# A change to a kernel

A Trainium2 kernel in Tile. Each change is traced through the code before it is run; then its result is given, and at the end why.

## The inputs

From the reference program:

~~~python
D_MODEL = 1024
BATCH = 1
SEQ = 512
DEPTH = 2
DEC_BATCH = 8
DEC_SEQ = 4
PAST_LEN = 4096
PAGE_SIZE = 128
N_RET_HEADS = 4
HD_QK = 128
HD_V = 256
D_RET_QK = N_RET_HEADS * HD_QK
D_RET_V = N_RET_HEADS * HD_V
D_CONV = 1024
CONV_W = 3
D_FF = 2816
CHUNK = 128
ROPE_BASE = 10000.0
NORM_EPS = 1e-6
N_NORMS = 6
IN_SIZES = (D_RET_QK, D_RET_QK, D_RET_V, D_RET_V, D_CONV, D_CONV, D_CONV, 2 * D_MODEL)
N_IN = sum(IN_SIZES)
kernel_name = "retention_shortconv_gated_hybrid_step"
_drawn_inputs = setup_inputs
def setup_inputs(seed: int = 0) -> dict:
    key = jax.random.key(seed)
    ks = jax.random.split(key, 16)
    f32 = jnp.float32
    def nrm(k, shape, scale):
        return jax.random.normal(k, shape, f32) * scale
    return {
        "x_prompt": nrm(ks[0], (BATCH, SEQ, D_MODEL), 1.0),
        "x_sample": nrm(ks[1], (DEC_BATCH, DEC_SEQ, D_MODEL), 1.0),
        "state_ret": nrm(ks[2], (DEPTH, DEC_BATCH, N_RET_HEADS, HD_QK, HD_V), 1.0),
        "state_conv": nrm(ks[3], (DEPTH, DEC_BATCH, CONV_W - 1, D_CONV), 0.5),
        "norms": 1.0 + nrm(ks[4], (DEPTH, N_NORMS, D_MODEL), 0.05),
        "w_ffn1_up": nrm(ks[5], (DEPTH, D_MODEL, 2 * D_FF), D_MODEL ** -0.5),
        "w_ffn1_down": nrm(ks[6], (DEPTH, D_FF, D_MODEL), D_FF ** -0.5),
        "w_in": nrm(ks[7], (DEPTH, D_MODEL, N_IN), D_MODEL ** -0.5),
        "conv_w": nrm(ks[8], (DEPTH, CONV_W, D_CONV), CONV_W ** -0.5),
        "w_ret_out": nrm(ks[9], (DEPTH, D_RET_V, D_MODEL), D_RET_V ** -0.5),
        "w_conv_out": nrm(ks[10], (DEPTH, D_CONV, D_MODEL), D_CONV ** -0.5),
        "w_o": nrm(ks[11], (DEPTH, D_MODEL, D_MODEL), D_MODEL ** -0.5),
        "w_ffn2_up": nrm(ks[12], (DEPTH, D_MODEL, 2 * D_FF), D_MODEL ** -0.5),
        "w_ffn2_down": nrm(ks[13], (DEPTH, D_FF, D_MODEL), D_FF ** -0.5),
    }
def setup_inputs(seed=0):
    import zlib
    import numpy as np
    out = dict(_drawn_inputs(seed))
    spreads = {}
    factors = {}
    for name, (base, spread) in spreads.items():
        noise = np.random.default_rng([zlib.crc32(name.encode()), seed]).standard_normal(out[name].shape)
        drawn = base * np.exp(spread * noise) if base else spread * noise
        out[name] = __import__('jax').numpy.asarray(drawn.astype(out[name].dtype))
    for name, factor in factors.items():
        out[name] = (out[name] * factor).astype(out[name].dtype)
    return out
~~~

## The kernel

This version passes the check below. Parts that the changes do not touch are left out, as marked.

~~~python
import math
from contextlib import ExitStack
import numpy as np
import concourse.bass as bass
import concourse.tile as tile
from concourse import mybir
F32 = mybir.dt.float32
F32R = mybir.dt.float32r
AF = mybir.ActivationFunctionType
ALU = mybir.AluOpType
DM = 1024
SEQ = 512
DEPTH = 2
NB = 8
TS = 4
NS = NB * TS
NT = SEQ + NS
HALF = NT // 2
PAST = 4096
NH = 4
DQK = 128
DV = 256
DFF = 2816
# ... lines 24 to 30 stand in the diff
C_ID, C_SEL = 2112, 2240
C_ZETA, C_ZS, C_MS, C_MB, C_NEG = 2368, 2372, 2388, 2516, 2524
# ... lines 33 to 41 stand in the diff
RSTD_AT = 5
WARM = 10
MM = 0.1157
# ... lines 45 to 57 left out
def constant_table():
    c = np.zeros((P, C_END), np.float32)
    half = DQK // 2
# ... lines 61 to 70 left out
    for h in range(NH):
        c[:, C_XI + h * P:C_XI + (h + 1) * P] = f32exp((idx + 1) * lg[h])[None, :]
        diff = idx[None, :] - idx[:, None]
        c[:, C_DM + h * P:C_DM + (h + 1) * P] = np.where(diff >= 0, f32exp(np.maximum(diff, 0) * lg[h]), 0)
        c[:, C_ZETA + h] = f32exp((P - 1 - idx) * lg[h])
        c[:, C_ZS + h * TS:C_ZS + (h + 1) * TS] = f32exp((TS - 1 - idx[:TS]) * lg[h])[None, :]
        row, col = np.arange(P) % NS, np.arange(NS)
        d = (col[None, :] % TS - row[:, None] % TS).astype(np.float32)
        same = (col[None, :] // TS == row[:, None] // TS) & (d >= 0)
        c[:, C_MS + h * NS:C_MS + (h + 1) * NS] = np.where(same, f32exp(np.maximum(d, 0) * lg[h]), 0)
    c[:, C_ID:C_ID + P] = np.eye(P)
# ... lines 82 to 84 left out
    for b in range(NB):
        c[:, C_MB + b] = (np.arange(P) % NS) // TS == b
    c[:, C_NEG] = -((np.arange(P) // NS) % 2)
    return c
# ... lines 89 to 94 stand in the diff
        self.cp = ctx.enter_context(tc.tile_pool(name="const", bufs=1))
        self.up = ctx.enter_context(tc.tile_pool(name="act", bufs=U_BUFS))
        self.tp = ctx.enter_context(tc.tile_pool(name="tmp", bufs=T_BUFS))
        self.wp = ctx.enter_context(tc.tile_pool(name="wts", bufs=1))
# ... lines 99 to 105 stand in the diff
    def name(self, s):
        self.uid += 1
        return f"{s}_{self.uid}"
    def u(self, s, dt=F32, shape=None):
# ... lines 110 to 149 stand in the diff
        xh, xl = mv
        for half, ps in banks:
            self.mm(ps, hi[:, ks], xh[:, self.hs(half)], k == 0, False)
            self.mm(ps, hi[:, ks], xl[:, self.hs(half)], False, False)
        for half, ps in banks:
            self.mm(ps, lo[:, ks], xh[:, self.hs(half)], False, k == nk - 1)
# ... lines 156 to 162 stand in the diff
        banks = [(0, self.ps()), (1, self.ps())]
        for k, m in enumerate(mv):
            self.step(i, k, len(mv), m, banks)
# ... lines 166 to 171 stand in the diff
        rest = j.evac(half, ps)
        if rest:
            rest()
    def tick(self, drain=False):
        while self.side and (drain or self.clock >= self.side[0][0]):
            self.side.pop(0)[1]()
    def square_sum(self, acc, half, src, f, later=None):
        nc = self.nc
        if f == 0:
            nc.scalar.activation(out=acc[:, self.hs(half)], in_=src, func=AF.Square)
            return
        q = self.t("sq")
        nc.scalar.activation(out=q, in_=src, func=AF.Square)
        a = acc[:, self.hs(half)]
        if f < KT - 1:
            nc.gpsimd.tensor_tensor(out=a, in0=a, in1=q, op=ALU.add)
            return
        def last():
            nc.vector.scalar_tensor_tensor(out=a, in0=q, scalar=EPS * DM / P, in1=a, op0=ALU.add, op1=ALU.add)
        if later is None:
            last()
        else:
            later.append(last)
    def urgent(self):
        return self.tc.high_priority(offset=URGENT)
    def parts(self, acc):
        hi, lo = self.t("ah", F32R), self.t("al", F32R)
# ... lines 199 to 201 left out
    def over_features(self, ps, terms, start=True, stop=True):
# ... lines 203 to 207 left out
    def rstd(self, terms, half, out, d, ps=None):
# ... lines 209 to 221 left out
    def gain(self, l, n, f):
        return self.par[:, (l * 6 + n) * KT + f:(l * 6 + n) * KT + f + 1]
    def ffn_jobs(self, ph):
        nc, a = self.nc, self.a
        l, n = ph["l"], ph["n"]
        up, down = a["w_up"], a["w_down"]
        jobs = []
        ph["y"] = {}
        for pi, (p0, p1) in enumerate(PARTS):
            hh = {}
            def pair(i, hh=hh):
                st = {}
                def mv():
                    return list(zip(ph["xh"], ph["xl"]))
                def ev_gate(half, ps):
                    g = st[half] = self.t("sg")
                    nc.vector.tensor_tensor(out=g, in0=ps[:, :HALF], in1=ph["r"][:, self.hs(half)], op=ALU.mult)
                    return lambda: nc.scalar.activation(out=g, in_=g, func=AF.Silu)
                def ev_up(half, ps):
                    if half == 0:
                        hh[i] = (self.u("hh", F32R), self.u("hl", F32R))
                    s = self.hs(half)
                    t = self.t("tu")
                    nc.vector.tensor_tensor(out=t, in0=ps[:, :HALF], in1=ph["r"][:, s], op=ALU.mult)
                    hi, lo = hh[i]
                    def rest():
                        nc.vector.tensor_tensor(out=t, in0=t, in1=st[half], op=ALU.mult)
                        nc.scalar.activation(out=hi[:, s], in_=t, func=AF.Copy)
# ... lines 250 to 257 stand in the diff
                    return [hh[i] for i in range(p0, p1)]
                def ev(half, ps):
                    s = self.hs(half)
                    if pi == 0:
                        if half == 0:
                            ph["y"][m] = self.u("y")
                        nc.scalar.activation(out=ph["y"][m][:, s], in_=ps[:, :HALF], func=AF.Copy)
                    else:
                        y = ph["y"][m][:, s]
                        nc.vector.tensor_tensor(out=y, in0=ps[:, :HALF], in1=y, op=ALU.add)
                        if last:
# ... lines 269 to 275 stand in the diff
        y, a = ph["y"][m][:, self.hs(half)], ph["yacc"][:, self.hs(half)]
        if ph.get("end") and half and m >= KT - 2:
            q = ph["sq"] = self.t("sq")
            self.nc.vector.tensor_tensor(out=q, in0=y, in1=y, op=ALU.mult)
            if m == KT - 2:
                self.nc.vector.scalar_tensor_tensor(out=a, in0=q, scalar=EPS * DM / P, in1=a, op0=ALU.add, op1=ALU.add)
            return
        later = ph.setdefault("last", []) if half else None
        self.square_sum(ph["yacc"], half, y, m, later)
    def mix_jobs(self, ph):
# ... lines 286 to 288 left out
        jobs = []
# ... lines 290 to 304 left out
        def head(h):
            st = {"h": h, "v": {}, "sg": {}}
# ... lines 307 to 315 left out
                def ev(half, ps):
                    if half == 0:
                        st["v"][e] = self.u("v")
                    s = self.hs(half)
                    nc.vector.tensor_tensor(out=st["v"][e][:, s], in0=ps[:, :HALF], in1=ph["r"][:, s], op=ALU.mult)
                return ev
            def ev_g(e):
                def ev(half, ps):
                    if half == 0:
                        st["sg"][e] = self.u("sg")
                    s = self.hs(half)
                    g = st["sg"][e][:, s]
                    nc.vector.tensor_tensor(out=g, in0=ps[:, :HALF], in1=ph["r"][:, s], op=ALU.mult)
                    nc.scalar.activation(out=g, in_=g, func=AF.Silu)
# ... lines 330 to 335 left out
        def conv(f):
            st = {}
# ... lines 338 to 340 left out
            def ev_xc(half, ps):
                if half == 0:
                    A = st["A"] = self.u("A")
                    S = st["S"] = self.tp.tile([P, NB, 6], F32, tag="as", bufs=2, name=self.name("as"))
                    nc.gpsimd.memset(A[:, 0:2], 0.0)
                    nc.gpsimd.tensor_copy(S[:, :, 0:2], ph["sc"][:, f])
                A, S = st["A"], st["S"]
# ... lines 348 to 382 left out
        def out_pair(m, wi, wo, hl, last):
            st = {}
# ... lines 385 to 421 left out
            def ev(half, ps):
                if half == 0:
                    ph["y"][m] = self.u("y")
                nc.scalar.activation(out=ph["y"][m][:, self.hs(half)], in_=ps[:, :HALF], func=AF.Copy)
                self.y_stats(ph, m, half)
# ... lines 427 to 431 left out
        first = len(jobs)
        for f in range(3):
            jobs += conv(f)
        jobs[first].before = square_r
        first = len(jobs)
        for m in range(KT):
            jobs += out_pair(m, I_GR, a["w_ret_out"], rhl, False)
        jobs[first].before = ready_ret
        first = len(jobs)
        for f in range(3, KT):
            jobs += conv(f)
        jobs[first].before = ready_conv
        jobs[-1].after = out_states
        for m in range(KT):
            jobs += out_pair(m, I_GC, a["w_conv_out"], bzhl, True)
        jobs[-1].before = ready_merged
        jobs += [wo(m) for m in range(KT)]
        return jobs
# ... lines 450 to 463 stand in the diff
        q, k, v, sg = st["q"], st["k"], st["v"], st["sg"]
        ident = self.c(C_ID, P)
        gam4 = float(self.g_sample[h])
        gamc = float(self.g_chunk[h])
        S = slice(SEQ, NT)
# ... lines 469 to 478 stand in the diff
        nc.vector.tensor_copy(k4[:, :, 0], kb)
        nc.vector.tensor_tensor(out=k4[:, :, 1], in0=kb, in1=k4[:, :, 0].bitcast(F32), op=ALU.subtract)
        for e in range(2):
            v4 = stk[:, 128 * (e + 1):128 * (e + 2)].rearrange("p (g i t) -> p g i t", i=2, g=2)
            vb = v[e][:, S].unsqueeze(1).to_broadcast([P, 2, NS])
            nc.vector.tensor_copy(v4[:, 0], vb)
            nc.vector.tensor_tensor(out=v4[:, 1], in0=vb, in1=v4[:, 0].bitcast(F32), op=ALU.subtract)
# ... lines 486 to 492 stand in the diff
        def load_state(g):
            s0 = d["s0", g] = self.u("s0", F32, [P, 2, DV])
            nc.gpsimd.dma_start(out=s0, in_=a["state_ret"][l, 2 * g:2 * g + 2, h].rearrange("b d e -> d b e"))
        def split_state(g):
            hi, lo = d["hl", g] = self.u("s0h", F32R, [P, 2, DV]), self.u("s0l", F32R, [P, 2, DV])
            nc.scalar.activation(out=hi, in_=d["s0", g], func=AF.Copy)
            nc.vector.tensor_tensor(out=lo, in0=d["s0", g], in1=hi.bitcast(F32), op=ALU.subtract)
        load_state(0)
        load_state(1)
        def s_transposes():
            ps = self.misc()
            for i in range(3):
                nc.tensor.transpose(ps[:, i * P:(i + 1) * P], stk[:, i * P:(i + 1) * P].bitcast(F32), ident)
            self.clock += 0.33
# ... lines 507 to 527 left out
        def s_group(g):
            px, py = self.misc(), self.misc()
            hi, lo = d.pop(("hl", g))
# ... lines 531 to 564 left out
        def p_tv(i):
            ps = self.misc()
            for c in range(2):
                for e in range(2):
                    at = (2 * i + c) * P
                    nc.tensor.transpose(ps[:, (2 * c + e) * P:(2 * c + e + 1) * P], v[e][:, at:at + P], ident)
            self.clock += 0.44
            d["vn", i] = self.u("vn")
            nc.scalar.activation(out=d["vn", i][:, :SEQ], in_=ps, func=AF.Copy)
        def p_scores():
            ps = self.misc()
            for c in range(4):
                cs = slice(c * P, (c + 1) * P)
                nc.tensor.matmul(out=ps[:, cs], lhsT=k[:, cs], rhs=q[:, cs], start=True, stop=True)
            self.clock += 0.87
# ... lines 580 to 590 stand in the diff
        def state(c):
            return d["S", (c - 1) // 2][:, ((c - 1) % 2) * DV:((c - 1) % 2 + 1) * DV]
        def p_states(i):
            ps = self.misc()
# ... lines 595 to 597 left out
            self.clock += 0.87
            d["S", i] = self.u("S")
# ... lines 600 to 615 left out
                    nc.tensor.matmul(out=ps[:, cs], lhsT=state(c)[:, e * P:(e + 1) * P], rhs=d["qx"][:, cs],
                                     start=False, stop=True)
# ... lines 618 to 632 left out
            nc.vector.scalar_tensor_tensor(out=d["acc"], in0=q1, scalar=EPS * DV / P, in1=d["acc"],
                                           op0=ALU.add, op1=ALU.add)
# ... lines 635 to 645 left out
        at = self.clock + (4.0 if h == 0 else 0.0)
# ... lines 647 to 651 left out
        self.side.sort(key=lambda task: task[0])
    def run_part(self, i, half, ps, k0=0, k1=KT):
        mv = self.jobs[i].mv()
        for k in range(k0, min(k1, len(mv))):
            self.step(i, k, len(mv), mv[k], [(half, ps)])
    def gpost(self, ph, f):
        at = (ph["l"] * 3 + ph["pre"] // 2) * KT + f
        return self.gp[:, at:at + 1]
    def pre_tiles(self, nxt):
        nxt["acc"], nxt["r"] = self.u("acc"), self.u("r")
        nxt["xh"] = [self.u("xh", F32R) for _ in range(KT)]
# ... lines 663 to 677 stand in the diff
        step = STEP if nxt else 0.8
        def scale(f):
            t = ts[f] = self.t("yg")
# ... lines 681 to 687 stand in the diff
        for f in range(KT):
            t = at + step * f
            ev(t, lambda f=f: scale(f))
            ev(t + step + 0.4, lambda f=f: add(f))
            if nxt is not None:
# ... lines 693 to 695 left out
    def finish(self, ev, ph, d):
        nc, s = self.nc, self.hs(1)
        ts = {}
        ps = self.misc()
        def gain(f):
            t = ts[f] = self.t("yg")
            nc.scalar.activation(out=t, in_=ph["y"][f][:, s], func=AF.Copy, scale=self.gpost(ph, f))
        def norm():
            self.over_features(ps, [ph["sq"]], start=False)
            self.rstd(None, 1, ph["ry"], DM, ps)
# ... lines 706 to 715 stand in the diff
            ev(0.2 if f == KT - 1 else 0.06 - d * max(0, 2 - f), lambda f=f: gain(f))
        ev(0.3, norm)
        for eng, tiles, cost in ((V, (0, 1, 2, 6, 7), 0.7), (G, (3, 4, 5), 1.45)):
            for n, f in enumerate(tiles):
                ev(1.0 + cost * n, lambda f=f, eng=eng: mult(f, eng))
                ev(1.0 + cost * (n + 1) + 0.01, lambda f=f, eng=eng: add(f, V if f == 5 else eng))
# ... lines 722 to 734 stand in the diff
        for n in range(3, HEAD):
            ev(at + n * d, lambda n=n: part(n))
        return banks
    def boundary(self, ph, nxt, i):
# ... lines 739 to 749 stand in the diff
            banks[n, half] = self.ps()
            self.run_part(i + n, half, banks[n, half], 0, RSTD_AT if (n, half) == (0, 1) else KT)
        def between():
            self.rstd([ph["yacc"][:, self.hs(0)]], 0, ph["ry"], DM)
            self.run_part(i, 1, banks[0, 1], RSTD_AT)
        for half in range(2):
            at = -d * TAIL * (2 - half)
            for n in range(TAIL):
                ev(at + d * n, lambda n=n, half=half: part(n, half))
                ev(at + d * (n + 1) + 0.1, lambda n=n, half=half: self.evac(self.jobs[i + n], half, banks[n, half]))
# ... lines 760 to 765 stand in the diff
        else:
            ev(LAST_B, lambda: ph["last"].pop()())
            ev(ONES_B, lambda: self.rstd([ph["yacc"][:, self.hs(1)]], 1, ph["ry"], DM))
            self.chain(ev, CHAIN_B, ph, nxt, 1)
            V, G = nc.vector, nc.gpsimd
            self.head_script(ev, nxt, i + TAIL)
            for hi, lo, eng in ((tb + d + 0.9, tb + d + 1.9, G), (tb + 2 * d + 0.9, tb + 2 * d + 1.9, G),
                                (tb + 3 * d + 2, 3.0, V), (tb + 4 * d + 2, 7.0, V), (6.0, 7.0, G), (20.0, 21.0, G)):
                self.later_prep(ev, hi, lo, eng)
        self.play(script)
        if nxt is not None:
            self.head_rest(nxt, i + TAIL)
    def play(self, script):
        E = mybir.EngineType
# ... lines 780 to 788 stand in the diff
        d = KT * 3 * MM
        if nxt["kind"] == "mix":
            self.mix_start(nxt)
        banks, out = [], [{}, {}]
        banks.append(self.head_part(ev, 0.0, nxt, i0, 0))
        def copy(n, half):
            t = out[half][n] = self.t("out")
            nc.scalar.activation(out=t, in_=banks[half][n][:, :HALF], func=AF.Copy)
        todo = []
        def rest(half):
            first = (3, 4) if nxt["kind"] == "mix" else ()
            for n in (*first, *(n for n in range(HEAD) if n not in first)):
                if n == 0 and first:
                    self.mix_tables(nxt, half)
                todo.append(self.jobs[i0 + n].evac(half, out[half].get(n, banks[half][n])))
            if half == 1:
                for fn in todo:
                    if fn:
                        fn()
        ev(ones_a * d + 0.5, lambda: self.rstd([nxt["acc"][:, self.hs(0)]], 0, nxt["r"], DM))
        banks.append(self.head_part(ev, HEAD * d, nxt, i0, 1))
        ev((HEAD + 3) * d + 0.5, lambda: self.rstd([nxt["acc"][:, self.hs(1)]], 1, nxt["r"], DM))
        for half in range(2):
            for n in range(3):
                ev((HEAD * half + 3) * d + 0.1 + 0.3 * n, lambda n=n, half=half: copy(n, half))
        ev((ones_a + 2) * d + 2.5, lambda: rest(0))
# ... lines 815 to 820 stand in the diff
        def ev(t, fn):
# ... lines 822 to 837 stand in the diff
        for n in range(3):
            load_w(n, 0)
        load_x(2, 4, A)
        load_x(4, 8, A)
# ... lines 842 to 848 stand in the diff
        def w_lo(n, g):
            ks = slice(512 * g, 512 * g + 512)
            nc.vector.tensor_tensor(out=hl[n][1][:, ks], in0=raw[n][:, ks], in1=hl[n][0][:, ks].bitcast(F32),
                                    op=ALU.subtract)
# ... lines 853 to 859 left out
        for fn in (lambda: x(0, 0), lambda: w(0, 0), lambda: w(1, 0), lambda: w(2, 0), lambda: x(1, 0), lambda: x(2, 0),
# ... lines 861 to 878 left out
        def sums():
            for n in range(KT):
                self.pre_sum(ph, n, 1, later)
        later = []
        ev(-1.0, more)
        ev(KT * 9 * MM + 1.0, sums)
        ev(KT * 3 * MM * HEAD + 3.0, lambda: later[0]())
        self.head_script(ev, ph, 0, HEAD)
        for hi, lo in ((18.0, 19.0), (20.0, 21.0)):
# ... lines 888 to 894 stand in the diff
                src = self.par[:, (l * 6 + 2 * n + 1) * KT:(l * 6 + 2 * n + 2) * KT]
                nc.vector.tensor_scalar(out=self.gp[:, (l * 3 + n) * KT:(l * 3 + n + 1) * KT], in0=src, scalar1=s,
                                        scalar2=None, op0=ALU.mult)
    def trunk(self):
        nc, a = self.nc, self.a
# ... lines 900 to 912 stand in the diff
        nc.gpsimd.tensor_copy(self.ones_r, self.ones)
        nc.gpsimd.memset(self.qm.bitcast(F32), 0.0)
        nc.gpsimd.memset(self.l1.bitcast(F32), 0.0)
        warm = self.misc()
        for _ in range(WARM):
            nc.tensor.matmul(out=warm[:, :P], lhsT=self.ones, rhs=self.ones, start=True, stop=True)
        phases, starts = [], []
        for l in range(DEPTH):
            phases += [dict(kind="ffn", l=l, n=0, pre=0), dict(kind="mix", l=l, pre=2), dict(kind="ffn", l=l, n=1, pre=4)]
        phases[-1]["end"] = True
        for ph in phases:
# ... lines 924 to 929 stand in the diff
            for i in range(starts[n] + HEAD, i1 - TAIL):
                self.run(i)
            self.boundary(ph, phases[n + 1] if n + 1 < len(phases) else None, i1 - TAIL)
def build(nc, dram):
    with tile.TileContext(nc) as tc, ExitStack() as ctx:
        t = Trunk(ctx, tc, dram)
# ... lines 936 to 942 left out
def kernel(**inputs):
# ... lines 944 to 969 left out
    dram = {n: nc.dram_tensor("in_" + n, v.shape, F32, kind="ExternalInput").ap() for n, v in arrays.items()}
    for n, s in outs.items():
        dram[n] = nc.dram_tensor("out_" + n, s, F32, kind="ExternalOutput").ap()
# ... lines 973 to 985 left out
~~~

## The check

Each version is built for the chip and then run in the instruction-level simulator with its race detector on. The run must end, and the outputs must be finite and agree with the reference within bounds. A version can fail by a data race, a semaphore race, a deadlock, NaN or inf, wrong values, a read of memory that it has not written, or a refusal by the build. The simulator fills memory that was never written with NaN and refuses most reads of bytes that still belong to an earlier tile. Tile gives a tile its slot at its first write; tiles of one tag take their slots in the order in which the code first writes them, while other ready work may be reordered; a deadlock over slots is found when the kernel is built. The race detector takes semaphore waits and drains, with what follows from them, as order. Queue order serves between TensorE's matmuls and transposes, except in the row-tile case below; on another engine it does not order a compute instruction's write after an earlier compute instruction's read, whatever the distance. It also counts as data races, when nothing orders them, two engines on one PSUM bank and 32-partition quadrant, reads included; two matmuls from different row tiles of one tiling mode into one bank and quadrant; and two Pool instructions in which different Q7 cores both read or both write the same 16 partitions, the cores being counted from each operand's start partition. A wait on an engine's compute instruction covers its earlier compute instructions. Most reads of SBUF or PSUM bytes last written under another tensor's name are refused, padding included.

## Change 1, to the kernel above

~~~diff
--- before.py
+++ after.py
@@ -24,7 +24,9 @@
 P = 128
 KT = DM // P
 FT = DFF // P
-PARTS = [(0, 8), (8, 15), (15, 22)]
+PARTS = [(0, 5), (5, 10), (10, 15), (15, 22)]
+PLAIN_PARTS = 1
+BUILD_AT = (6, 9, 11, 13)
 EPS = 1e-6
 QK_SCALE = DQK ** -0.5
 C_COS, C_SIN, C_XI, C_DM = 0, 544, 1088, 1600
@@ -33,9 +35,9 @@
 C_END = 2528
 I_Q, I_K, I_V, I_G, I_BG, I_CG, I_XC, I_GR, I_GC = 0, 4, 8, 16, 24, 32, 40, 48, 56
 RAW_BUFS = 3
-HL_BUFS = 6
+HL_BUFS = 5
 LOOK = 4
-U_BUFS = 47
+U_BUFS = 54
 T_BUFS = 12
 TAIL = 5
 HEAD = 5
@@ -89,6 +91,9 @@
 class Job:
     def __init__(self, w, mv, evac, before=None, after=None):
         self.w, self.mv, self.evac, self.before, self.after = w, mv, evac, before, after
+class Pair:
+    def __init__(self, w1, w2, ops, first, rest, after=None):
+        self.w1, self.w2, self.ops, self.first, self.rest, self.after = w1, w2, ops, first, rest, after
 class Trunk:
     def __init__(self, ctx, tc, a):
         self.tc, self.nc, self.a = tc, tc.nc, a
@@ -99,7 +104,14 @@
         self.pp = ctx.enter_context(tc.tile_pool(name="psum", bufs=1, space=bass.MemoryType.PSUM))
         self.uid = 0
         self.jobs = []
-        self.n_loaded = self.n_prepped = 0
+        self.banks = self.pp.tile([P, 8 * 512], F32, tag="banks", name="banks")
+        self.dp = ctx.enter_context(tc.tile_pool(name="dram", bufs=1, space=bass.MemoryType.DRAM))
+        self.xd = self.dp.tile([KT, P, NT], F32, tag="xd", name="xd")
+        self.turn = {"mm": 0, "misc": 0, "x": 0, "yz": 0}
+        self.of_mix(False)
+        self.steps, self.loads = [], []
+        self.n_loaded = self.n_stepped = self.n_freed = 0
+        self.last_step, self.load_of = {}, {}
         self.raw, self.hl = {}, {}
         self.side = []
         self.clock = 0.0
@@ -110,40 +122,108 @@
         return self.up.tile(shape or [P, NT], dt, tag="u", name=self.name(s))
     def t(self, s, dt=F32):
         return self.tp.tile([P, HALF], dt, tag="t", name=self.name(s))
+    def of_mix(self, mix):
+        self.sets = {"mm": (0, 1, 2, 3), "misc": (4, 5, 6, 7)} if mix else {
+            "mm": (0, 1, 2, 3, 4, 5), "misc": (6, 7), "x": (0, 1), "yz": (2, 4)}
+    def bank(self, kind, n=1):
+        which = self.sets[kind]
+        b = which[self.turn[kind] % len(which)]
+        self.turn[kind] += 1
+        return self.banks[:, 512 * b:512 * (b + n)]
     def ps(self):
-        return self.pp.tile([P, 512], F32, tag="mm", bufs=4, name=self.name("mm"))
+        return self.bank("mm")
     def misc(self):
-        return self.pp.tile([P, 512], F32, tag="misc", bufs=4, name=self.name("misc"))
+        return self.bank("misc")
     def c(self, at, n, rows=P):
-        return self.const[:rows, at:at + n]
+        return self.const[:rows, at - C_ID:at - C_ID + n]
     def hs(self, half):
         return slice(half * HALF, (half + 1) * HALF)
+    def plan(self):
+        for i, j in enumerate(self.jobs):
+            if isinstance(j, Pair):
+                a, b = self.to_load(j.w1), self.to_load(j.w2)
+                self.steps += [(i, fn) for fn in self.pair_steps(i, a, b)]
+            else:
+                self.load_of[i] = a = self.to_load(j.w)
+                self.steps.append((i, lambda i=i, a=a: self.prep_hi(i, a)(self.nc.vector)))
+            self.last_step[i] = len(self.steps)
+    def to_load(self, w):
+        self.loads.append(w)
+        return len(self.loads) - 1
     def load(self, upto):
-        while self.n_loaded < min(upto, len(self.jobs)):
-            w = self.jobs[self.n_loaded].w
+        while self.n_loaded < min(upto, len(self.loads)):
+            w = self.loads[self.n_loaded]
             n = w.shape[1]
             r = self.wp.tile([P, 1024], F32, tag="raw", bufs=RAW_BUFS, name=self.name("raw"))
             self.nc.sync.dma_start(out=r[:, :n], in_=w)
             self.raw[self.n_loaded] = (r, n)
             self.n_loaded += 1
-    def prep_hi(self):
-        i = self.n_prepped
-        self.load(i + 1)
-        r, n = self.raw.pop(i)
-        hi = self.wp.tile([P, 1024], F32R, tag="whi", bufs=HL_BUFS, name=self.name("whi"))
-        lo = self.wp.tile([P, 1024], F32R, tag="wlo", bufs=HL_BUFS, name=self.name("wlo"))
+    def loaded(self, a):
+        self.load(a + 1)
+        return self.raw[a]
+    def freed(self, a):
+        del self.raw[a]
+        self.n_freed += 1
+        self.load(self.n_freed + RAW_BUFS)
+    def parts_of_weights(self, n=1024, tag="w", bufs=HL_BUFS):
+        return [self.wp.tile([P, n], F32R, tag=tag + x, bufs=bufs, name=self.name(tag + x)) for x in ("hi", "lo")]
+    def prep_hi(self, i, a):
+        r, n = self.loaded(a)
+        hi, lo = self.parts_of_weights()
         self.nc.scalar.activation(out=hi[:, :n], in_=r[:, :n], func=AF.Copy)
         self.hl[i] = (hi, lo)
-        self.n_prepped += 1
         def prep_lo(eng):
             eng.tensor_tensor(out=lo[:, :n], in0=r[:, :n], in1=hi[:, :n].bitcast(F32), op=ALU.subtract)
-            self.load(i + 1 + RAW_BUFS)
+            self.freed(a)
         return prep_lo
+    def cut(self, hl, r):
+        hi, lo = hl
+        self.nc.scalar.activation(out=hi, in_=r, func=AF.Copy)
+        self.nc.vector.tensor_tensor(out=lo, in0=r, in1=hi.bitcast(F32), op=ALU.subtract)
+        return hl
+    def pair_steps(self, i, a, b):
+        nc, d = self.nc, {}
+        hl = self.hl[i] = {}
+        H = slice(0, 512), slice(512, 1024)
+        def s_a():
+            hl["A"] = self.cut(self.parts_of_weights(), self.loaded(a)[0])
+        def s_13():
+            ra, rb = self.loaded(a)[0], self.loaded(b)[0]
+            s = d["13"] = self.wp.tile([P, 1024], F32, tag="sums", bufs=2, name=self.name("s13"))
+            nc.vector.tensor_tensor(out=s[:, H[0]], in0=ra[:, H[0]], in1=rb[:, H[0]], op=ALU.add)
+            nc.vector.tensor_tensor(out=s[:, H[1]], in0=rb[:, H[0]], in1=rb[:, H[1]], op=ALU.add)
+        def s_24():
+            ra, s1 = self.raw[a][0], d["13"][:, H[1]]
+            s = d["24"] = self.wp.tile([P, 1024], F32, tag="sums", bufs=2, name=self.name("s24"))
+            nc.vector.tensor_tensor(out=s[:, H[0]], in0=s1, in1=ra[:, H[0]], op=ALU.add)
+            nc.vector.tensor_tensor(out=s[:, H[1]], in0=s[:, H[0]], in1=ra[:, H[1]], op=ALU.add)
+            self.freed(a)
+        def c_24():
+            hl["24"] = self.cut(self.parts_of_weights(), d.pop("24"))
+        def c_13():
+            hl["13"] = self.cut(self.parts_of_weights(), d.pop("13"))
+        def c_22():
+            hl["22"] = self.cut(self.parts_of_weights(512, "v", 1), self.raw[b][0][:, H[1]])
+            self.freed(b)
+        return [s_a, s_13, s_24, c_24, c_13, c_22]
+    def step_on(self, n):
+        while n > 0 and self.n_stepped < len(self.steps):
+            i, fn = self.steps[self.n_stepped]
+            self.n_stepped += 1
+            fn()
+            n -= 1
     def prep(self, upto):
-        while self.n_prepped < min(upto, len(self.jobs)):
-            self.prep_hi()(self.nc.vector)
-    def mm(self, ps, w, x, start, stop):
-        self.nc.tensor.matmul(out=ps[:, :HALF], lhsT=w, rhs=x, start=start, stop=stop)
+        if upto > 0:
+            self.step_on(self.last_step[min(upto, len(self.jobs)) - 1] - self.n_stepped)
+    def prep_plain(self, upto, plain):
+        while self.n_stepped < len(self.steps) and self.steps[self.n_stepped][0] < upto:
+            pair = isinstance(self.jobs[self.steps[self.n_stepped][0]], Pair)
+            if pair and plain == 0:
+                return
+            plain -= pair
+            self.step_on(1)
+    def mm(self, ps, w, x, start, stop, again=False):
+        self.nc.tensor.matmul(out=ps[:, :HALF], lhsT=w, rhs=x, start=start, stop=stop, skip_group_check=again)
     def step(self, i, k, nk, mv, banks):
         hi, lo = self.hl[i]
         ks = slice(k * P, (k + 1) * P)
@@ -156,7 +236,11 @@
         self.clock += 3 * len(banks) * 0.1157
     def run(self, i):
         j = self.jobs[i]
-        self.prep(i + 1 + LOOK)
+        if isinstance(j, Pair):
+            self.run_pair(i, j)
+            return
+        self.prep(i + 1)
+        self.prep_plain(i + 1 + LOOK, 2)
         if j.before:
             j.before()
         mv = j.mv()
@@ -166,6 +250,45 @@
             self.tick()
         for half, ps in banks:
             self.evac(j, half, ps)
+        if j.after:
+            j.after()
+    def run_pair(self, i, j):
+        nc = self.nc
+        self.prep(i + 1)
+        hl, ops = self.hl[i], j.ops()
+        X, YZ = self.bank("x"), self.bank("yz", 2)
+        Y, Z = YZ[:, :512], YZ[:, 512:]
+        yz = YZ.rearrange("p (b t) -> p b t", b=2)[:, :, :HALF]
+        st = self.tp.tile([P, 3, HALF], F32, tag="st", bufs=2, name=self.name("st"))
+        V = nc.vector
+        def product(w, at, o, ps, start):
+            hi, lo = hl[w]
+            for k in range(KT // 2):
+                ks = slice(at + k * P, at + (k + 1) * P)
+                xh, xl = ops[o][k]
+                self.mm(ps, hi[:, ks], xh, start and k == 0, False, not start)
+                self.mm(ps, hi[:, ks], xl, False, False, not start)
+                self.mm(ps, lo[:, ks], xh, False, k == KT // 2 - 1, not start)
+        product("A", 0, "B11", X, True)
+        nc.scalar.activation(out=st[:, 0], in_=X[:, :HALF], func=AF.Copy)
+        self.step_on(1)
+        product("24", 0, "T2", Y, True)
+        product("13", 512, "T1", Z, True)
+        V.tensor_tensor(out=st[:, 1:3], in0=yz, in1=st[:, 0:1].to_broadcast([P, 2, HALF]), op=ALU.add)
+        self.step_on(1)
+        product("A", 512, "B21", X, False)
+        j.first(X[:, :HALF])
+        self.step_on(1)
+        product("13", 0, "T3", Y, False)
+        V.tensor_tensor(out=st[:, 2], in0=Y[:, :HALF], in1=st[:, 2], op=ALU.add)
+        self.step_on(1)
+        product("24", 512, "B22", Z, False)
+        self.step_on(1)
+        product("22", 0, "T4", Y, False)
+        V.tensor_tensor(out=st[:, 0:2], in0=yz, in1=st[:, 0:2], op=ALU.add)
+        j.rest(st)
+        self.step_on(1)
+        self.clock += 84 * MM
         if j.after:
             j.after()
     def evac(self, j, half, ps):
@@ -250,8 +373,23 @@
                         nc.vector.tensor_tensor(out=lo[:, s], in0=t, in1=hi[:, s].bitcast(F32), op=ALU.subtract)
                     return rest
                 return [Job(up[l, n, i], mv, ev_gate), Job(up[l, n, FT + i], mv, ev_up)]
+            def fast(i, hh=hh):
+                st = {}
+                def first(c11):
+                    st["g"] = self.u("g")
+                    nc.scalar.activation(out=st["g"][:, :HALF], in_=c11, func=AF.Silu)
+                def rest(c):
+                    g = st.pop("g")
+                    hi, lo = hh[i] = (self.u("hh", F32R), self.u("hl", F32R))
+                    nc.scalar.activation(out=g[:, HALF:], in_=c[:, 1], func=AF.Silu)
+                    g2 = g.rearrange("p (b t) -> p b t", b=2)
+                    nc.vector.scalar_tensor_tensor(out=g2, in0=c[:, 0:3:2], scalar=-1.0, in1=g2,
+                                                   op0=ALU.mult, op1=ALU.mult)
+                    nc.scalar.activation(out=hi, in_=g, func=AF.Copy)
+                    nc.vector.tensor_tensor(out=lo, in0=g, in1=hi.bitcast(F32), op=ALU.subtract)
+                return [Pair(up[l, n, i], up[l, n, FT + i], lambda: ph["ops"], first, rest)]
             for i in range(p0, p1):
-                jobs += pair(i)
+                jobs += pair(i) if pi < PLAIN_PARTS else fast(i)
             def dn(m, pi=pi, p0=p0, p1=p1, hh=hh):
                 last = pi == len(PARTS) - 1
                 def mv():
@@ -269,7 +407,40 @@
                             self.y_stats(ph, m, half)
                 return Job(down[l, n, m, :, p0 * P:p1 * P], mv, ev)
             jobs += [dn(m) for m in range(KT)]
+        ph["ops"] = {o: [None] * (KT // 2) for o in ("B11", "B21", "B22", "T1", "T2", "T3", "T4")}
+        for k, at in enumerate(BUILD_AT):
+            jobs[at].after = lambda k=k: self.build_ops(ph, k)
         return jobs
+    def build_ops(self, ph, k):
+        nc, V, l = self.nc, self.nc.vector, ph["l"]
+        A, B = self.hs(0), self.hs(1)
+        n = []
+        for f in (k, k + KT // 2):
+            t = self.u("n")
+            V.scalar_tensor_tensor(out=t, in0=self.x[f], scalar=self.gain(l, ph["pre"], f), in1=ph["r"],
+                                   op0=ALU.mult, op1=ALU.mult)
+            n.append(t)
+            self.spill(f)
+        n1, n2 = n
+        b11 = self.u("b11", F32R)
+        nc.scalar.activation(out=b11[:, A], in_=n1[:, A], func=AF.Copy)
+        V.tensor_tensor(out=b11[:, B], in0=n1[:, A], in1=b11[:, A].bitcast(F32), op=ALU.subtract)
+        t13, t24 = self.u("t13"), self.u("t24")
+        V.tensor_tensor(out=t13[:, A], in0=n1[:, A], in1=n1[:, B], op=ALU.subtract)
+        V.tensor_tensor(out=t13[:, B], in0=n2[:, B], in1=n1[:, B], op=ALU.subtract)
+        V.scalar_tensor_tensor(out=t24[:, A], in0=t13[:, A], scalar=-1.0, in1=n2[:, B], op0=ALU.mult, op1=ALU.subtract)
+        V.scalar_tensor_tensor(out=t24[:, B], in0=t24[:, A], scalar=-1.0, in1=n2[:, A], op0=ALU.mult, op1=ALU.subtract)
+        b2, p13, p24 = [self.cut((self.u("oh", F32R), self.u("ol", F32R)), t) for t in (n2, t13, t24)]
+        for o, hl, s in (("B21", b2, A), ("B22", b2, B), ("T1", p13, A), ("T3", p13, B), ("T2", p24, A), ("T4", p24, B)):
+            ph["ops"][o][k] = (hl[0][:, s], hl[1][:, s])
+        ph["ops"]["B11"][k] = (b11[:, A], b11[:, B])
+    def spill(self, f):
+        if self.x_changed:
+            self.nc.gpsimd.dma_start(out=self.xd[f], in_=self.x[f])
+    def fill(self):
+        self.x = [self.u("x") for _ in range(KT)]
+        for f in range(KT):
+            self.nc.gpsimd.dma_start(out=self.x[f], in_=self.xd[f] if self.x_changed else self.a["x"][f])
     def y_stats(self, ph, m, half):
         if m == 0 and half == 0:
             ph["yacc"] = self.u("yacc")
@@ -450,14 +621,17 @@
     def mix_start(self, ph):
         nc, l = self.nc, ph["l"]
         ph["cosr"], ph["sinr"] = self.u("cosr"), self.u("sinr")
+        ph["xi"], ph["dm"] = self.u("xi"), self.u("dm")
+        for t, at, n in (("cosr", C_COS, NT), ("sinr", C_SIN, NT), ("xi", C_XI, SEQ), ("dm", C_DM, SEQ)):
+            nc.gpsimd.dma_start(out=ph[t][:, :n], in_=self.a["consts"][:, at:at + n])
         ph["sc"] = self.tp.tile([P, KT, NB, 2], F32, tag="sc", bufs=1, name=self.name("sc"))
         ph["cs"] = self.tp.tile([P, KT, 18], F32, tag="cs", bufs=1, name=self.name("cs"))
         nc.gpsimd.dma_start(out=ph["sc"], in_=self.a["state_conv"][l])
     def mix_tables(self, ph, half):
         nc, s = self.nc, self.hs(half)
         r = ph["r"][:, s]
-        nc.vector.tensor_tensor(out=ph["cosr"][:, s], in0=r, in1=self.c(C_COS, NT)[:, s], op=ALU.mult)
-        nc.vector.tensor_tensor(out=ph["sinr"][:, s], in0=r, in1=self.c(C_SIN, NT)[:, s], op=ALU.mult)
+        for t in (ph["cosr"][:, s], ph["sinr"][:, s]):
+            nc.vector.tensor_tensor(out=t, in0=r, in1=t, op=ALU.mult)
     def retention(self, ph, st):
         nc, a = self.nc, self.a
         h, l = st["h"], ph["l"]
@@ -469,10 +643,11 @@
         d = {}
         def bj(ap):
             return ap.rearrange("p (b j) -> p b j", j=TS)
-        def every_b(at):
-            return self.c(at, TS).unsqueeze(1).to_broadcast([P, NB, TS])
+        def every_b(ap):
+            return ap.unsqueeze(1).to_broadcast([P, NB, TS])
+        xi, dm = ph["xi"][:, h * P:(h + 1) * P], ph["dm"][:, h * P:(h + 1) * P]
         kz, qx = self.tp.tile([P, NS], F32, tag="s", bufs=4, name=self.name("kz")), None
-        nc.vector.tensor_tensor(out=bj(kz), in0=bj(k[:, S]), in1=every_b(C_ZS + h * TS), op=ALU.mult)
+        nc.vector.tensor_tensor(out=bj(kz), in0=bj(k[:, S]), in1=every_b(self.c(C_ZS + h * TS, TS)), op=ALU.mult)
         stk = self.u("stk", F32R)
         k4 = stk[:, 0:128].rearrange("p (i g t) -> p i g t", i=2, g=2)
         kb = kz.unsqueeze(1).to_broadcast([P, 2, NS])
@@ -486,7 +661,7 @@
         kr = self.u("kr")
         nc.vector.tensor_copy(kr[:, 0:128].rearrange("p (i t) -> p i t", i=4), k[:, S].unsqueeze(1).to_broadcast([P, 4, NS]))
         qx = self.tp.tile([P, NS], F32, tag="s", bufs=4, name=self.name("qx"))
-        nc.vector.tensor_tensor(out=bj(qx), in0=bj(q[:, S]), in1=every_b(C_XI + h * P), op=ALU.mult)
+        nc.vector.tensor_tensor(out=bj(qx), in0=bj(q[:, S]), in1=every_b(xi[:, :TS]), op=ALU.mult)
         qm = self.qm.rearrange("p (b c) -> p b c", c=P + TS)
         nc.vector.tensor_copy(qm[:, :, 0:TS], bj(qx))
         nc.vector.tensor_tensor(out=qm[:, :, NS:NS + TS], in0=bj(qx), in1=qm[:, :, 0:TS].bitcast(F32), op=ALU.subtract)
@@ -580,11 +755,11 @@
             d["sc"] = self.u("scm")
             nc.vector.tensor_tensor(out=d["sc"][:, :SEQ].rearrange("p (c i) -> p c i", c=4),
                                     in0=ps.rearrange("p (c i) -> p c i", c=4),
-                                    in1=self.c(C_DM + h * P, P).unsqueeze(1).to_broadcast([P, 4, P]), op=ALU.mult)
+                                    in1=dm.unsqueeze(1).to_broadcast([P, 4, P]), op=ALU.mult)
             d["qx"] = self.u("qxi")
             nc.vector.tensor_tensor(out=d["qx"][:, :SEQ].rearrange("p (c i) -> p c i", c=4),
                                     in0=q[:, :SEQ].rearrange("p (c i) -> p c i", c=4),
-                                    in1=self.c(C_XI + h * P, P).unsqueeze(1).to_broadcast([P, 4, P]), op=ALU.mult)
+                                    in1=xi.unsqueeze(1).to_broadcast([P, 4, P]), op=ALU.mult)
         def vn(c, e0, e1):
             at = (c % 2) * DV
             return d["vn", c // 2][:, at + e0:at + e1]
@@ -663,15 +838,15 @@
         nxt["xl"] = [self.u("xl", F32R) for _ in range(KT)]
     def pre_hi(self, nxt, f, half):
         s = self.hs(half)
-        self.nc.scalar.activation(out=nxt["xh"][f][:, s], in_=self.x[:, f, s], func=AF.Copy,
+        self.nc.scalar.activation(out=nxt["xh"][f][:, s], in_=self.x[f][:, s], func=AF.Copy,
                                   scale=self.gain(nxt["l"], nxt["pre"], f))
     def pre_lo(self, nxt, f, half):
         s = self.hs(half)
         self.nc.vector.scalar_tensor_tensor(
-            out=nxt["xl"][f][:, s], in0=self.x[:, f, s], scalar=self.gain(nxt["l"], nxt["pre"], f),
+            out=nxt["xl"][f][:, s], in0=self.x[f][:, s], scalar=self.gain(nxt["l"], nxt["pre"], f),
             in1=nxt["xh"][f][:, s].bitcast(F32), op0=ALU.mult, op1=ALU.subtract)
     def pre_sum(self, nxt, f, half, later=None):
-        self.square_sum(nxt["acc"], half, self.x[:, f, self.hs(half)], f, later)
+        self.square_sum(nxt["acc"], half, self.x[f][:, self.hs(half)], f, later)
     def chain(self, ev, at, ph, nxt, half):
         nc, s = self.nc, self.hs(half)
         ts = {}
@@ -681,7 +856,7 @@
             nc.vector.scalar_tensor_tensor(out=t, in0=ph["y"][f][:, s], scalar=self.gpost(ph, f), in1=ph["ry"][:, s],
                                            op0=ALU.mult, op1=ALU.mult)
         def add(f):
-            x = self.x[:, f, s]
+            x = self.x[f][:, s]
             nc.vector.tensor_tensor(out=x, in0=x, in1=ts.pop(f), op=ALU.add)
             if nxt is None:
                 nc.sync.dma_start(out=self.a["y"][f, :, s], in_=x)
@@ -706,10 +881,11 @@
         def mult(f, eng):
             eng.tensor_tensor(out=ts[f], in0=ts[f], in1=ph["ry"][:, s], op=ALU.mult)
         def add(f, eng):
-            x = self.x[:, f, s]
+            x = self.x[f][:, s]
             eng.tensor_tensor(out=x, in0=x, in1=ts[f], op=ALU.add)
         def store(f0, f1):
-            nc.sync.dma_start(out=self.a["y"][f0:f1, :, s].rearrange("f p t -> p f t"), in_=self.x[:, f0:f1, s])
+            for f in range(f0, f1):
+                nc.sync.dma_start(out=self.a["y"][f, :, s], in_=self.x[f][:, s])
         V, G = nc.vector, nc.gpsimd
         ev(0.05, lambda: self.over_features(ps, [ph["yacc"][:, s]], stop=False))
         for f in range(KT):
@@ -722,13 +898,15 @@
         for f0, f1, at in ((0, 2, 2.5), (2, 3, 3.2), (3, 5, 4.2), (5, 8, 6.0)):
             ev(at, lambda f0=f0, f1=f1: store(f0, f1))
     def head_part(self, ev, at, nxt, i0, half):
-        banks = [self.ps() for _ in range(3)]
+        banks = []
         d = KT * 3 * MM
         def step(k):
+            if not banks:
+                banks.extend(self.ps() for _ in range(3))
             for n in range(3):
                 self.step(i0 + n, k, KT, (nxt["xh"][k], nxt["xl"][k]), [(half, banks[n])])
         def part(n):
-            banks.append(self.misc() if n == 4 else self.ps())
+            banks.append(self.misc() if n == 4 and nxt["kind"] == "mix" else self.ps())
             self.run_part(i0 + n, half, banks[n])
         for k in range(KT):
             ev(at + k * d / KT * 3, lambda k=k: step(k))
@@ -739,11 +917,13 @@
         nc, script = self.nc, []
         def ev(t, fn):
             script.append((t, len(script), fn))
+        self.fill()
+        self.x_changed = True
         mvs = [self.jobs[i + n].mv() for n in range(TAIL)]
         d = len(mvs[0]) * 3 * MM
         tb = -d * TAIL
         banks = {}
-        self.prep(i + HL_BUFS)
+        self.prep(i + TAIL)
         self.tc.keep_in_program_order(nc.scalar.preload_act_table(AF.Abs_reciprocal_sqrt))
         ph["ry"] = self.u("ry")
         def part(n, half):
@@ -760,6 +940,7 @@
         ev(tb + RSTD_AT * 3 * MM, between)
         if nxt is not None:
             self.pre_tiles(nxt)
+            ev(-0.001, lambda: self.of_mix(nxt["kind"] == "mix"))
         self.chain(ev, tb + CHAIN_A, ph, nxt, 0)
         if nxt is None:
             self.finish(ev, ph, d)
@@ -780,9 +961,16 @@
         with self.tc.manual_schedule(engines={E.DVE, E.Activation, E.Pool}):
             for _, _, fn in sorted(script, key=lambda e: e[:2]):
                 fn()
+    def n_stepped_job(self):
+        i = self.steps[self.n_stepped][0]
+        self.n_stepped += 1
+        return i, self.load_of[i]
     def later_prep(self, ev, hi, lo, eng):
         d = []
-        ev(hi, lambda: d.append(self.prep_hi()))
+        def first():
+            i, a = self.n_stepped_job()
+            d.append(self.prep_hi(i, a))
+        ev(hi, first)
         ev(lo, lambda: d[0](eng))
     def head_script(self, ev, nxt, i0, ones_a=3):
         nc = self.nc
@@ -815,6 +1003,9 @@
         nxt["rest"] = lambda: rest(1)
     def head_rest(self, nxt, i0):
         nxt["rest"]()
+        if nxt["kind"] == "mix":
+            for f in range(KT):
+                self.spill(f)
     def begin(self, ph):
         nc, a = self.nc, self.a
         script = []
@@ -822,16 +1013,16 @@
             script.append((t, len(script), fn))
         nc.scalar.preload_act_table(AF.Abs_reciprocal_sqrt)
         nc.sync.dma_start(out=self.par, in_=a["norms"])
-        xin = a["x"].rearrange("f p t -> p f t")
+        self.x = [self.u("x") for _ in range(KT)]
         raw = [self.wp.tile([P, 1024], F32, tag="raw", bufs=RAW_BUFS, name=self.name("raw")) for _ in range(3)]
         hl = self.hl
         for n in range(3):
-            hl[n] = (self.wp.tile([P, 1024], F32R, tag="whi", bufs=HL_BUFS, name=self.name("whi")),
-                     self.wp.tile([P, 1024], F32R, tag="wlo", bufs=HL_BUFS, name=self.name("wlo")))
+            hl[n] = self.parts_of_weights()
         self.pre_tiles(ph)
         A, B = self.hs(0), self.hs(1)
         def load_x(f0, f1, s):
-            nc.sync.dma_start(out=self.x[:, f0:f1, s], in_=xin[:, f0:f1, s])
+            for f in range(f0, f1):
+                nc.sync.dma_start(out=self.x[f][:, s], in_=a["x"][f, :, s])
         def load_w(n, g):
             nc.sync.dma_start(out=raw[n][:, 512 * g:512 * g + 512], in_=self.jobs[n].w[:, 512 * g:512 * g + 512])
         load_x(0, 2, A)
@@ -842,7 +1033,7 @@
         for n in range(3):
             load_w(n, 1)
         load_x(0, 4, B)
-        self.n_loaded = self.n_prepped = 3
+        self.n_loaded = self.n_stepped = self.n_freed = 3
         def w_hi(n, g):
             ks = slice(512 * g, 512 * g + 512)
             nc.scalar.activation(out=hl[n][0][:, ks], in_=raw[n][:, ks], func=AF.Copy)
@@ -888,7 +1079,7 @@
             self.later_prep(ev, hi, lo, nc.gpsimd)
         self.play(script)
         self.head_rest(ph, 0)
-        nc.sync.dma_start(out=self.const, in_=a["consts"])
+        nc.sync.dma_start(out=self.const, in_=a["consts"][:, C_ID:])
         nc.sync.dma_start(out=self.cw, in_=a["conv_w"])
         for l in range(DEPTH):
             for n, s in ((0, 0.5), (1, 1.0), (2, 0.5)):
@@ -900,13 +1091,12 @@
         lg = log_gammas()
         self.g_chunk = f32exp(np.float32(P) * lg)
         self.g_sample = f32exp(np.float32(TS) * lg)
-        self.const = self.cp.tile([P, C_END], F32, tag="ct", name="ct")
+        self.const = self.cp.tile([P, C_END - C_ID], F32, tag="ct", name="ct")
         self.par = self.cp.tile([P, DEPTH * 6 * KT], F32, tag="par", name="par")
         self.cw = self.cp.tile([P, DEPTH * 3 * KT], F32, tag="cw", name="cw")
         self.gp = self.cp.tile([P, DEPTH * 3 * KT], F32, tag="gp", name="gp")
         self.qm = self.cp.tile([P, NB * (P + TS)], F32R, tag="qm", name="qm")
         self.l1 = self.cp.tile([P, P], F32R, tag="l1", name="l1")
-        self.x = self.cp.tile([P, KT, NT], F32, tag="x", name="x")
         self.ones = self.cp.tile([P, P], F32, tag="ones", name="ones")
         self.ones_r = self.cp.tile([P, P], F32R, tag="ones_r", name="ones_r")
         nc.gpsimd.memset(self.ones, 1.0)
@@ -924,6 +1114,8 @@
             starts.append(len(self.jobs))
             self.jobs += self.mix_jobs(ph) if ph["kind"] == "mix" else self.ffn_jobs(ph)
         starts.append(len(self.jobs))
+        self.plan()
+        self.x_changed = False
         self.begin(phases[0])
         for n, ph in enumerate(phases):
             i1 = starts[n + 1]
~~~

### Trace

1. Diff, in order.
 - `PARTS` becomes 5, 5, 5, 7; `HL_BUFS` 6 to 5; `U_BUFS` 47 to 54.
 - `Pair`, plus one PSUM tile `banks` [128, 4096] in place of tags "mm" and "misc".
 - DRAM tile `xd`; `of_mix` bank sets.
 - Weight preparation becomes a list of steps, with tags "whi", "wlo", "vhi", "vlo", "sums".
 - `run_pair` (tag "st"), `fast`, `build_ops`, `spill`, `fill`.
 - Rotary, xi and dm tables move from the constant tile to "u" tiles; the constant tile starts at `C_ID`.
 - `x` becomes eight "u" tiles; `head_part` takes its banks lazily; `begin` and `trunk` follow.

2. Is the algebra right? Let A11, A12 be the gate weight halves, U1, U2 the up halves, B11 = n1[A], B12 = n1[B], B21 = n2[A], B22 = n2[B].
 - The sums are A11+U1, U1+U2, U1+U2+A11, and that plus A12. They are the seven-product Winograd sums for up weights taken negative, two of them with sign flipped.
 - `t13[:, A]` = B11-B12 and `t24[:, A]` = -(B11-B12)-B22 carry the matching flips. `t13[:, B]` = B22-B12 and `t24[:, B]` = -t24[A]-B21 are unflipped.
 - st0 = P1; then st1 = P1+P6, st2 = P1+P5. X adds P2, giving C11. Y becomes P6+P7, so st2 = P1+P5+P6+P7 = C22. Z becomes P5+P3, and Y gains the "22" product.
 - `st[:, 0:2]` then holds C21 and C12. `c[:, 0:3:2]` picks C21 and C22, and scalar -1.0 restores the up sign. `silu` goes on C11 and `c[:, 1]` = C12. The values agree.

3. PSUM accumulation in a pair. `start and k == 0` is true once each for X, Y and Z; later products use start=False. The Trainium skill's PSUM page says a matmul without the first flag adds where the bit is set, and VectorE and ScalarE accesses do not change bits. X is bank 0 or 1 and YZ is (2,3) or (4,5), so no other group clears them. DVE reads sit between products on the same tile, where Tile orders same-bank accesses. `yz` is the one PSUM input of its instruction; `st` is SBUF.

4. A single tile no longer holds back reuse of a bank whose reader is written later. Is any reader late?
 - Head into ffn, six banks: half 0 takes five; half 1 starts on the sixth, then the first two, copied at 8.4 against 13.9. Part 3 at 22.2 takes the third, already copied. Part 4 takes the fourth, evacuated by `rest(0)` at 16.4.
 - Head into mix, four banks plus misc: part 3 of half 1 reuses the bank read at 16.4. Good, because `banks.extend` is now lazy and the switch at -0.001 precedes it.
 - Tail: evacuation n comes 0.1 after part n+1 starts, so two banks are live.
 - `finish` holds misc bank m over two accumulation parts; only the `rstd` in `between` takes another, the other of the two.
 The mix side tasks' full bodies are left out; those printed take and read their bank in one call.

5. Space. Old: u 47*2176 = 102272, x 17408, const 10112, weights 15*4096 = 61440; 191232 bytes. New: u 117504, const 416*4 = 1664, raw 12288, whi/wlo 40960, v 4096, sums 8192, st 2*3264 = 6528; 191232 bytes. The totals match exactly, so it fits.

6. Slots of "u" in ffn. After job 6: x 8, xh and xl 16, r 1, hh/hl 6, new 7 plus 4 temporaries: 42. Job 13: x 2, r, hh 10, ops 28, y 4, temporaries 4: 49. Last part: ops 28, y 8, hh 14, g 2: 52. Boundary to mix: x 8, hh 14, y 8, tables 4, yacc, ry, acc, r, xh 8, xl 8: 54. Exactly full, yet no wait is needed before the tail frees hh. Head evacuation to new tiles comes at 16.4, after that.

7. Weight slots, steps by hand. Local job 14: `prep_plain(19, 2)` does s_a and s_13 of pair 18; slots 14-17 and A make five. Job 15: s_24, c_24. Job 16: c_13, c_22. Job 17: s_a and s_13 of pair 19. Pair 18 then runs shifted by two: s_24, c_24, c_13 (takes A18, whose last product is written), c_22, s_a(20), s_13(20).

8. Here c_22(19) is written before `product("22", ...)` of pair 18, while tag "vhi" has one slot. Is that a cycle? The new write waits for that product. The product needs only T4, the older weight and the Y read already written on DVE. This is outside `play`'s `manual_schedule`, so the ready matmul may be placed first; nothing the product needs waits for c_22. It delays, without closing a loop.

9. The same question for pair 50: its six calls prepare dn 53 to 58 while A, 24, 13, 51 and 52 hold all five slots. 53, 54 and 55 wait for products of pair 50; 56 to 58 wait for jobs 51 to 53. Jobs 51 and 52 already have weights and 53 waits only for a product of pair 50, and their hh come from pair 50 without any of these slots. Tag order stays 53..58, so no cycle. `n_stepped` then stands at the next phase's job 0, as `load_of` in `later_prep` requires; Pairs are never reached there.

10. Boundary preparation: first hi at tb+d+0.9, after tail job 0's second half; the next three follow their releases; the fifth at 6.0, after 0. The sixth at 20.0 waits for head job 0, whose last matmul needs half-1 xh, earlier in the script. In `begin`, the 18.0 and 20.0 preparations wait for head jobs with five slots. The x half-1 preparation there is in left-out lines; the head reads it from 13.9 on, and `sums` stands at 9.3. Some risk remains unseen.

11. Is x right after reload? Phase 0: `x_changed` False, so no spill, and `fill` reads `a["x"]`, still equal. Later ffn phases spill f = k and k+4 for k 0..3 (all eight) after `x` is final. Mix spills all eight in `head_rest`. `fill` reads `xd` written under that tile's name, so Tile orders it. Closures read `self.x[f]` during play, after `fill`.

12. Tables: `mix_start` writes cosr, sinr, xi and dm by DMA before `mix_tables` multiplies in place. Only 512 columns of xi and dm are read. `c(at)` subtracts `C_ID`, and printed users all have at >= 2112. `g[:, :HALF]` and `g[:, HALF:]` are both written before `g2`. `jobs[n].w` in `begin` meets plain Jobs 0..2.

13. Weighing. No fault was followed to a failure. The riskiest new access is the reuse of PSUM banks inside one tile; the copy at `(HEAD * half + 3) * d + 0.1` and `rest(0)` at 16.4 close it. Next come the slot waits of steps 8 to 10, where a build-time deadlock would show first. The forecast is a pass, with deadlock the likeliest alternative.

Verdict before the run: it passes the check (chance of passing: 75 in 100).

### Result

The version read memory that it had not written, or went out of bounds.

~~~text
RuntimeError: Attempt to read data for sbuf tensor wlo_596_4523 (id: 609) accessed memory that's potentially conflicting with
  - wlo_524_4011 (line 169, 
~~~

## Trying a fix

The cut message says that a read through wlo_596_4523 met bytes last written as wlo_524_4011. The only weight read printed ahead of its write is in `boundary`. `self.prep(i + TAIL)` prepares five jobs, where `self.prep(i + HL_BUFS)` prepared six, so the `later_prep` list starts at head job 0. Its third entry, low part at 3.0, now serves head job 2, likely wlo_596. `step(0)` at 0.0 reads it. The low part must come before 0.0 and after tail job 2 ends at tb+3d: tb+3d+3 is -1.86 or -2.55. An earlier write needs no sixth slot. A related ordering slip: counts give turn 258 after mix, so the last tail bank 257%4=1 is overwritten at 0.0 before its evacuation at 0.1; `of_mix` must continue after the live bank.

~~~diff
--- before.py
+++ after.py
@@ -124,4 +124,6 @@
         return self.tp.tile([P, HALF], dt, tag="t", name=self.name(s))
     def of_mix(self, mix):
+        if self.turn["mm"]:
+            self.turn["mm"] = (self.turn["mm"] - 1) % len(self.sets["mm"]) + 1
         self.sets = {"mm": (0, 1, 2, 3), "misc": (4, 5, 6, 7)} if mix else {
             "mm": (0, 1, 2, 3, 4, 5), "misc": (6, 7), "x": (0, 1), "yz": (2, 4)}
@@ -952,5 +954,5 @@
             self.head_script(ev, nxt, i + TAIL)
             for hi, lo, eng in ((tb + d + 0.9, tb + d + 1.9, G), (tb + 2 * d + 0.9, tb + 2 * d + 1.9, G),
-                                (tb + 3 * d + 2, 3.0, V), (tb + 4 * d + 2, 7.0, V), (6.0, 7.0, G), (20.0, 21.0, G)):
+                                (tb + 3 * d + 2, tb + 3 * d + 3, V), (tb + 4 * d + 2, 7.0, V), (6.0, 7.0, G), (20.0, 21.0, G)):
                 self.later_prep(ev, hi, lo, eng)
         self.play(script)
~~~

Head jobs 0 to 2 then have both parts written before 0.0, and jobs 3 and 4 by 7.0, ahead of 8.3 and 11.1. The early write waits only for tail job 2, so a slot cycle is unlikely, and no space is added. After mix the head takes the three banks after the live one: 4, 5, 0 while bank 3 is read after the first mix, and 2, 3, 4 while bank 1 is read after the second. Left-out mix bodies that hold a misc bank over several calls, or wrong values in later phases, remain the main risks; a pass is somewhat likelier. Chance of passing: 68 in 100.

The patched version passed the check.

The pass confirms that the head job 2 read no longer precedes its write; it was not run on a chip. The patch cures the fault, and Winograd pairs, five slots and bank sets stay. "must come before 0.0 and after tail job 2 ends" is too loose below: the printed bound is its `hi` at tb+3d+2. "257%4=1" guesses at left-out mix bodies, so the `of_mix` hunk, tested only with the other, is not proven needed; evacuating before 0.0 would serve too.

## Why change 1 failed

The rule that decides the case comes from the check's statement: most reads of SBUF or PSUM bytes last written under another tensor's name are refused. `play` calls its callbacks in time order, so a `lo` written by a later callback is not there for an earlier `step(k)`; a tile's name from `prep_hi` gives it no bytes.

Before the change, the prepared head job 0 shifted the list, so the entry with 3.0 served head job 3, first read at 3d = 8.33. By the code's emission order a chip would also multiply by stale low parts; the size of the error was not run.

The trace in hindsight. Step 10 stopped short. It checked when slots are released for each `hi` ("the next three follow their releases") and the sixth's wait, but never paired the `lo` times with the job each entry now prepares, nor with that job's first reader.

Step 1 listed `HL_BUFS` 6 to 5, yet no step took up `self.prep(i + HL_BUFS)` changing to `self.prep(i + TAIL)`. Writing entry 3 = head job 2, `lo` at 3.0, against `for n in range(3)` in `step(k)` at 0.0 would have shown a read before the write. Entries 1 and 2 finish before 0.0, and entries 4 and 5 at 7.0 precede 8.33 and 11.1; only the third is late.

Step 13 then ranked slot deadlock as the likeliest alternative, though the danger was the order of emission. The failing version was built and ran up to this read, so no build-time deadlock stood behind steps 8 and 9, and the patched version passed with those lines unchanged.

Step 4 argued too little: the last tail bank is read only at 0.1, after the head takes three banks at 0.0. `bank` picks by `self.turn[kind] % len(which)`, so a change of set size between 4 and 6 can hand out that same bank, and that the switch at -0.001 comes first does not exclude it. So the claim of step 13 that the copy and `rest(0)` close the reuse of banks is too wide: both read head banks, and neither covers the last tail bank. The patched version continues after the live bank; no run showed the overlap itself.

To carry over. When a change alters how many jobs are prepared before a hand-timed script, re-pair every scripted write, both `hi` and `lo`, with the job it now serves and compare its time with that job's first read.
